# A change to a kernel

A Trainium2 kernel in raw Bass for eight cores. Each change is traced through the code before it is run; then its result is given, and at the end why.

## The inputs

From the reference program:

~~~python
D_MODEL = 2048
BATCH = 8
SEQ = 2048
DEPTH = 1
HEAD_DIM = 64
BLOCK = 128
SWA_WINDOW = 128
SWA_Q_HEADS = (D_MODEL // 2) // HEAD_DIM
SWA_KV_HEADS = max(1, SWA_Q_HEADS // 8)
SWA_GROUP = SWA_Q_HEADS // SWA_KV_HEADS
DIFF_V_DIM = 2 * HEAD_DIM
DIFF_HEADS = (D_MODEL // 2) // DIFF_V_DIM
D_FF = -(-(8 * D_MODEL) // (3 * 256)) * 256
PLE_DIM = 256
EPS = 1e-6
W_SWA_Q = SWA_Q_HEADS * HEAD_DIM
W_SWA_KV = SWA_KV_HEADS * HEAD_DIM
W_DIFF_QK = DIFF_HEADS * 2 * HEAD_DIM
W_DIFF_V = DIFF_HEADS * DIFF_V_DIM
IN_WIDTH = W_SWA_Q + 2 * W_SWA_KV + 2 * W_DIFF_QK + W_DIFF_V
SPLITS = tuple(int(c) for c in np.cumsum([W_SWA_Q, W_SWA_KV, W_SWA_KV, W_DIFF_QK, W_DIFF_QK]))
MIX_WIDTH = W_SWA_Q + W_DIFF_V
kernel_name = "hybrid_swa_sink_diff_attn_block"
def setup_inputs(seed: int = 0) -> dict:
    key = jax.random.key(seed)
    ks = jax.random.split(key, 24)
    f32 = jnp.float32
    def w(k, shape, fan_in):
        return jax.random.normal(k, shape, f32) * (fan_in ** -0.5)
    def gain(k, shape):
        return 1.0 + 0.01 * jax.random.normal(k, shape, f32)
    return {
        "x": jax.random.normal(ks[0], (BATCH, SEQ, D_MODEL), f32),
        "p": jax.random.normal(ks[1], (DEPTH, BATCH, SEQ, PLE_DIM), f32),
        "g_attn": gain(ks[2], (DEPTH, D_MODEL)),
        "w_in": w(ks[3], (DEPTH, D_MODEL, IN_WIDTH), D_MODEL),
        "qn_swa": gain(ks[4], (DEPTH, HEAD_DIM)),
        "kn_swa": gain(ks[5], (DEPTH, HEAD_DIM)),
        "sinks": jax.random.normal(ks[6], (DEPTH, SWA_Q_HEADS), f32),
        "qn_diff": gain(ks[7], (DEPTH, HEAD_DIM)),
        "kn_diff": gain(ks[8], (DEPTH, HEAD_DIM)),
        "lambda_q1": 0.1 * jax.random.normal(ks[9], (DEPTH, HEAD_DIM), f32),
        "lambda_k1": 0.1 * jax.random.normal(ks[10], (DEPTH, HEAD_DIM), f32),
        "lambda_q2": 0.1 * jax.random.normal(ks[11], (DEPTH, HEAD_DIM), f32),
        "lambda_k2": 0.1 * jax.random.normal(ks[12], (DEPTH, HEAD_DIM), f32),
        "g_sub": gain(ks[13], (DEPTH, DIFF_V_DIM)),
        "w_out": w(ks[14], (DEPTH, MIX_WIDTH, D_MODEL), MIX_WIDTH),
        "g_ffn": gain(ks[15], (DEPTH, D_MODEL)),
        "w_gate": w(ks[16], (DEPTH, D_MODEL, D_FF), D_MODEL),
        "w_up": w(ks[17], (DEPTH, D_MODEL, D_FF), D_MODEL),
        "w_down": w(ks[18], (DEPTH, D_FF, D_MODEL), D_FF),
        "g_ple": gain(ks[19], (DEPTH, D_MODEL)),
        "w_ple_gate": w(ks[20], (DEPTH, D_MODEL, D_MODEL), D_MODEL),
        "w_ple_proj": w(ks[21], (DEPTH, PLE_DIM, D_MODEL), PLE_DIM),
        "g_ple_out": gain(ks[22], (DEPTH, D_MODEL)),
    }
~~~

## The kernel

This version passes the check below. Parts that the changes do not touch are left out, as marked.

~~~python
import numpy as np
from contextlib import ExitStack
import concourse.bass as bass
import concourse.mybir as mybir
from concourse.bass_utils import run_bass_kernel_spmd
F32 = mybir.dt.float32
BF16 = mybir.dt.bfloat16
ALU = mybir.AluOpType
AF = mybir.ActivationFunctionType
S = 2048
D = 2048
DFF = 5632
NF = DFF // 128
EPS = 1e-6
NEG = -30000.0
COMPUTE = ('pe', 'act', 'dve', 'pool', 'sp')
class Prog:
    def __init__(self, nc):
        self.nc = nc
        self.engs = {e: [] for e in COMPUTE}
        self.lanes = {e: [] for e in COMPUTE}
        self.res_w = {}
        self.res_r = {}
        self.bar = set()
    def barrier(self):
        self.bar = {(ln, len(lst) - 1) for ln, lst in self.lanes.items() if lst}
    def op(self, eng, fn, reads=(), writes=(), lane=None):
        ln = lane or eng
        if ln not in self.lanes:
            self.lanes[ln] = []
        best = {}
        def need(dl, di):
            if dl not in COMPUTE:
                if dl == ln:
                    return
                di = len(self.lanes[dl]) - 1
            if best.get(dl, -1) < di:
                best[dl] = di
        for r in reads:
            w = self.res_w.get(r)
            if w is not None:
                need(*w)
        for w in writes:
            lw = self.res_w.get(w)
            if lw is not None:
                need(*lw)
            for dl, di in self.res_r.get(w, {}).items():
                need(dl, di)
        for dl, di in self.bar:
            need(dl, di)
        deps = set(best.items())
        idx = len(self.lanes[ln])
        ent = dict(eng=eng, fn=fn, deps=deps, lane=ln, idx=idx, flag=(lane is not None),
                   dma=(lane is not None))
        self.lanes[ln].append(ent)
        self.engs[eng].append(ent)
        for r in reads:
            self.res_r.setdefault(r, {})[ln] = idx
        for w in writes:
            self.res_w[w] = (ln, idx)
            self.res_r[w] = {}
        return (ln, idx)
    def emit(self):
# ... lines 64 to 66 left out
        for eng in COMPUTE:
            for e in self.engs[eng]:
                for (ln, i) in e['deps']:
                    self.lanes[ln][i]['flag'] = True
        for ln, lst in self.lanes.items():
            if lst:
                lst[-1]['flag'] = True
        for ln, lst in self.lanes.items():
            c = 0
            for e in lst:
                if e['flag']:
                    c += 16 if e['dma'] else 1
                e['cnt'] = c
        with ExitStack() as st:
            sems = {}
            for ln, lst in self.lanes.items():
                if lst:
                    sems[ln] = st.enter_context(nc.semaphore("s_" + ln))
            block = st.enter_context(nc.Block())
            totals = {ln: lst[-1]['cnt'] for ln, lst in self.lanes.items() if lst}
            def run(engname, engobj):
                waited = {}
                for e in self.engs[engname]:
                    for (ln, i) in sorted(e['deps']):
                        v = self.lanes[ln][i]['cnt']
                        if waited.get(ln, 0) < v:
                            engobj.wait_ge(sems[ln], v)
                            waited[ln] = v
                    ins = e['fn'](engobj)
                    if e['flag']:
                        ins.then_inc(sems[e['lane']], 16 if e['dma'] else 1)
                if engname == 'sp':
                    for ln, v in totals.items():
                        if waited.get(ln, 0) < v:
                            engobj.wait_ge(sems[ln], v)
            if self.engs['pe']:
                block.tensor(lambda eng: run('pe', eng))
            if self.engs['act']:
                block.scalar(lambda eng: run('act', eng))
            if self.engs['dve']:
                block.vector(lambda eng: run('dve', eng))
            if self.engs['pool']:
                block.gpsimd(lambda eng: run('pool', eng))
            block.sync(lambda eng: run('sp', eng))
C_GATTN, C_GFFN, C_GPLE, C_GPO = 0, 16, 32, 48
C_QNS, C_KNS, C_QND, C_KND, C_GSUB = 64, 65, 66, 67, 68
C_SINK = 69
C_LQ1, C_LK1, C_LQ2, C_LK2 = 77, 141, 205, 269
C_SROW = 333
C_GSROW = 349
NCST = 480
def build_nc():
    nc = bass.Bass("TRN2", target_bir_lowering=False)
    dt_in = lambda n, s, d=F32: nc.dram_tensor(n, s, d, kind="ExternalInput").ap()
    xT = dt_in("xT", [D, S])
    pT = dt_in("pT", [256, S])
    w_in = dt_in("w_in", [17, 128, 16, 256])
    w_out = dt_in("w_out", [8, 128, 16, 256])
    w_gate = dt_in("w_gate", [NF // 2, 128, 16, 256])
    w_up = dt_in("w_up", [NF // 2, 128, 16, 256])
    w_down = dt_in("w_down", [16, 128, NF, 128])
    w_pg = dt_in("w_pg", [8, 128, 16, 256])
    w_pp = dt_in("w_pp", [256, D])
    w_ppT = dt_in("w_ppT", [128, 16, 256])
    cstd = dt_in("cst", [128, NCST])
    tb_swa = dt_in("tb_swa", [128, 4096])
    aug = dt_in("aug", [48, S])
    tb_c = dt_in("tb_c", [128, 256])
    outT = nc.dram_tensor("outT", [D, S], F32, kind="ExternalOutput").ap()
    hbuf = nc.dram_tensor("hbuf", [D, S], F32, kind="Internal").ap()
    ybuf = nc.dram_tensor("ybuf", [D, S], BF16, kind="Internal").ap()
    ubuf = nc.dram_tensor("ubuf", [D, S // 2], BF16, kind="Internal").ap()
    vbuf = nc.dram_tensor("vbuf", [D, S // 2], BF16, kind="Internal").ap()
    ARENA_B = 204 * 1024
    with ExitStack() as st:
        T = lambda name, shape, dt: st.enter_context(nc.sbuf_tensor(name, shape, dt))
        arena = T("arena", [128, ARENA_B // 2], BF16)
        cst = T("cstt", [128, NCST], F32)
        drv = T("drv", [128, 32], F32)
        ones_f = T("ones_f", [128, 128], F32)
        blk_b = T("blk_b", [128, 128], BF16)
        cb = T("cb", [128, 256], BF16)
        est = T("est", [128, 16], F32)
        sm = T("sm", [128, 64], F32)
        psall = st.enter_context(nc.psum_tensor("psall", [128, 4096], F32))
        ps = [psall[:, i * 512:(i + 1) * 512] for i in range(8)]
        p = Prog(nc)
        PSR = ['ps%d' % i for i in range(8)]
        class Arena:
            def __init__(self):
                self.off = 0
            def reset(self):
                self.off = 0
            def alloc(self, shape, dt):
                esz = 2 if dt == BF16 else 4
                n = int(np.prod(shape[1:]))
                nb = n * esz
                assert nb % 4 == 0
# ... lines 165 to 174 left out
        A = Arena()
        def alloc_at(off, shape, dt):
            sv = A.off
            A.off = off
            v = A.alloc(shape, dt)
            A.off = sv
            return v
        def MM(out, lhsT, rhs, start, stop, reads, writes, skip=False):
            p.op('pe', lambda e: e.matmul(out, lhsT=lhsT, rhs=rhs, start=start, stop=stop, skip_group_check=skip),
                 reads, writes)
        def TP(out, in_, reads, writes):
            p.op('pe', lambda e: e.transpose(out, in_, cb[:, 128:256]), list(reads) + ['cb'], writes)
        def psb(i):
            return ps[i].bitcast(BF16)
        smc = [0]
        def sm_next():
            i = smc[0] % 16
            smc[0] += 1
            return sm[:, i * 4:i * 4 + 4], 'sm%d' % i
        def bcast(ap, n):
            return bass.AP(ap.tensor, ap.offset, [list(ap.ap[0]), [1, 4], [0, n]])
        def ACT(out, in_, func, reads, writes, **kw):
            p.op('act', lambda e: e.activation(out=out, in_=in_, func=func, **kw), reads, writes)
        def TT(out, in0, in1, op, reads, writes, eng='dve'):
            p.op(eng, lambda e: e.tensor_tensor(out=out, in0=in0, in1=in1, op=op), reads, writes)
        def STT(out, in0, scalar, in1, op0, op1, reads, writes):
            p.op('dve', lambda e: e.scalar_tensor_tensor(out=out, in0=in0, scalar=scalar, in1=in1, op0=op0, op1=op1),
                 reads, writes)
        def TS(out, in0, s1, s2, op0, op1, reads, writes):
            p.op('dve', lambda e: e.tensor_scalar(out=out, in0=in0, scalar1=s1, scalar2=s2, op0=op0, op1=op1),
                 reads, writes)
        def DMA(eng, out, in_, reads, writes, lane):
            p.op(eng, lambda e: e.dma_start(out=out, in_=in_), reads, writes, lane=lane)
        class Buf:
            def __init__(self, offkb, shape, dt):
                self.off = int(offkb * 1024)
                esz = 2 if dt == BF16 else 4
                self.esz = esz
                self.shape = shape
                self.ap = alloc_at(self.off, shape, dt)
                self.nb = int(np.prod(shape[1:])) * esz
                self.row = int(np.prod(shape[2:])) if len(shape) > 2 else 0
            def pages(self, lo=0, hi=None):
                hi = self.nb // self.esz if hi is None else hi
                a = self.off + lo * self.esz
                z = self.off + hi * self.esz
                return [('pg', i) for i in range(a // 1024, (z + 1023) // 1024)]
            def all(self):
                return self.pages()
            def cols(self, c0, c1):
                return self.ap[:, c0:c1], self.pages(c0, c1)
            def at(self, i, c0=0, c1=None):
                c1 = self.row if c1 is None else c1
                return self.ap[:, i, c0:c1], self.pages(i * self.row + c0, i * self.row + c1)
        class BRing:
            def __init__(self, name, bufs):
                self.name, self.bufs, self.i = name, bufs, 0
            def next(self):
                k = self.i % len(self.bufs)
                self.i += 1
                return self.bufs[k], "d_%s%d" % (self.name, k)
        DMA('sp', cst[:], cstd, [], ['cst'], 'd_cst')
        DMA('pool', cb[:], tb_c, [], ['cb'], 'd_cb')
        maskb = cb[:, 0:128]
        p.op('dve', lambda e: e.memset(ones_f[:], 1.0), [], ['ones_f'])
        p.op('dve', lambda e: e.memset(blk_b[:], 0.0), [], ['blk_b'])
        p.op('dve', lambda e: e.memset(blk_b[0:64, 0:64], 1.0), [], ['blk_b'])
        p.op('dve', lambda e: e.memset(blk_b[64:128, 64:128], 1.0), [], ['blk_b'])
        TS(drv[:, 0:1], cst[:, C_QNS:C_QNS + 1], 0.125, None, ALU.mult, ALU.bypass, ['cst'], ['drv'])
        TS(drv[:, 1:2], cst[:, C_QND:C_QND + 1], 0.125, None, ALU.mult, ALU.bypass, ['cst'], ['drv'])
        lam_b = Buf(118, [128, 128], F32)
        lam_t = lam_b.ap
        TT(lam_t[:, 0:64], cst[:, C_LQ1:C_LQ1 + 64], cst[:, C_LK1:C_LK1 + 64], ALU.mult, ['cst'], lam_b.all())
        TT(lam_t[:, 64:128], cst[:, C_LQ2:C_LQ2 + 64], cst[:, C_LK2:C_LK2 + 64], ALU.mult, ['cst'], lam_b.all())
        p.op('dve', lambda e: e.reduce_sum(out=drv[:, 12:13], in_=lam_t[:, 0:64], axis=mybir.AxisListType.X),
             lam_b.all(), ['drv'])
        p.op('dve', lambda e: e.reduce_sum(out=drv[:, 13:14], in_=lam_t[:, 64:128], axis=mybir.AxisListType.X),
             lam_b.all() + ['drv'], ['drv'])
        ACT(drv[:, 14:16], drv[:, 12:14], AF.Exp, ['drv'], ['drv'])
        ACT(est[:], cst[:, C_SROW:C_SROW + 16], AF.Exp, ['cst'], ['est'])
        TT(drv[:, 3:4], drv[:, 15:16], drv[:, 14:15], ALU.subtract, ['drv'], ['drv'])
        TS(drv[:, 3:4], drv[:, 3:4], -0.2, None, ALU.add, ALU.bypass, ['drv'], ['drv'])
        TS(cst[:, C_GSROW:C_GSROW + 128], cst[:, C_GSROW:C_GSROW + 128], 0.8, None, ALU.mult, ALU.bypass,
           ['cst'], ['gs'])
        XPC = [Buf(142 + 8 * i, [128, 4, 512], F32) for i in range(6)]
        uT = Buf(0, [128, 16, S], BF16)
# ... lines 261 to 264 left out
        tbl = Buf(152, [128, 8, 512], F32)
        yst_r = BRing('yst', [Buf(168 + 4 * i, [128, 4, 512], BF16) for i in range(2)])
        e_r = BRing('e', [Buf(176 + i, [128, 512], BF16) for i in range(6)])
        ta_r = BRing('ta', [Buf(182 + 2 * i, [128, 512], F32) for i in range(3)])
        yk_r = BRing('yk', [Buf(188 + i, [128, 512], BF16) for i in range(2)])
        sqn_r = BRing('sqn', [Buf(190 + 2 * i, [128, 512], F32) for i in range(2)])
        hi_r = BRing('hi', [Buf(194 + i, [128, 512], BF16) for i in range(2)])
        lo_r = BRing('lo', [Buf(196 + i, [128, 512], BF16) for i in range(2)])
        rt_r = BRing('rt', [Buf(198 + 2 * i, [128, 512], F32) for i in range(3)])
        dq = [[Buf(88 + 16 * s_ + 4 * m, [128, S], BF16) for m in range(2)] for s_ in range(2)]
        dk = [[Buf(96 + 16 * s_ + 4 * m, [128, S], BF16) for m in range(2)] for s_ in range(2)]
        vd = [Buf(o, [128, 16, 130], BF16) for o in (142, 147, 120, 125)]
        at_r = BRing('at', [Buf(o, [128, 4, 128], F32) for o in (130, 132)])
        od_r = BRing('od', [Buf(o, [128, 4, 128], F32) for o in (134, 168)])
        sqd_b = Buf(170, [128, 4, 128], F32)
        ytk_r = BRing('ytk', [Buf(o, [128, 4, 128], BF16) for o in (172, 173)])
        ys_r = BRing('ys', [Buf(o, [128, 512], BF16) for o in (174, 175, 182)])
        clk = [0.0]
        dfr = []
        busy = [False]
        def pe(ns):
            clk[0] += ns
            run_dfr()
        def run_dfr(force=False):
            if busy[0]:
                return
            busy[0] = True
            while dfr:
                i = min(range(len(dfr)), key=lambda a: dfr[a][0])
                if dfr[i][0] > clk[0] and not force:
                    break
                dfr.pop(i)[1]()
            busy[0] = False
        def later(ns, fn):
            dfr.append((clk[0] + ns, fn))
        sct = [0]
        pend = set()
        sbo = []
        def sbank():
            if sbo:
                return sbo[0]
            b = sct[0] % 3
            sct[0] += 1
            return b
        fil = []
        crd = [0.0]
        def fill(ns):
            crd[0] += ns
            while fil and crd[0] > 0:
                t0 = clk[0]
                c, fn = fil.pop(0)
                fn()
                pe(c)
                crd[0] -= clk[0] - t0
        def fill_all():
            crd[0] = 0.0
            while fil:
                c, fn = fil.pop(0)
                fn()
                pe(c)
        def fil_cost():
            return sum(c for c, _ in fil) * 1.1
        wtl = {}
        def wload(i, rd=()):
            if i < 17:
                wtl[i] = wB[i % 3]
                DMA('pool', wB[i % 3].ap, w_in[i], rd, wB[i % 3].all(), 'd_wB%d' % (i % 3))
        pct = [0]
        pbanks = [[7, 3, 4, 5, 6]]
        def pbank():
            b = pbanks[0][pct[0] % len(pbanks[0])]
            pct[0] += 1
            assert ('bank', b) not in pend
            return b
        def qk_chunk(wi, c0, tc, dsts, gcol):
            st_ = {}
            out = []
            def mm(k):
                if k == 0:
                    st_['b'] = pbank()
                b = st_['b']
                wap, wpg = wtl[wi].at(k, c0, c0 + 128)
                uap, upg = uT.at(k, tc * 512, tc * 512 + 512)
                assert (k, tc) in normed
                MM(ps[b], wap, uap, k == 0, k == 15, wpg + upg, [PSR[b]])
                if k == 15:
                    post()
            def post():
                b = st_['b']
                for d in dsts:
                    pend.update(d[3])
                pend.add(('bank', b))
                sq, _ = sqn_r.next()
                ACT(sq.ap, ps[b], AF.Square, [PSR[b]], sq.all())
                def split():
                    hi, _ = hi_r.next()
                    lo, _ = lo_r.next()
                    if cast_eng[0] == 'act':
                        ACT(hi.ap, sq.ap, AF.Copy, sq.all(), hi.all())
                    else:
                        p.op('dve', lambda e: e.tensor_copy(out=hi.ap, in_=sq.ap), sq.all(), hi.all())
                    TT(lo.ap, sq.ap, hi.ap, ALU.subtract, sq.all() + hi.all(), lo.all(), eng='pool')
                    def ss():
                        s_ = sbank()
                        rt, _ = rt_r.next()
                        MM(ps[s_], blk_b[:], hi.ap, True, False, ['blk_b'] + hi.all(), [PSR[s_]])
                        MM(ps[s_], blk_b[:], lo.ap, False, True, ['blk_b'] + lo.all(), [PSR[s_]])
                        clk[0] += 432
                        ACT(rt.ap, ps[s_], AF.Ln, [PSR[s_]], rt.all(), scale=1.0 / 64, bias=EPS)
                        ACT(rt.ap, rt.ap, AF.Exp, rt.all(), rt.all(), scale=-0.5)
                        def fin():
                            for (r0, r1, dap, dpg) in dsts:
                                STT(dap, ps[b][r0:r1, :], gcol[r0:r1, :], rt.ap[r0:r1, :], ALU.mult, ALU.mult,
                                    [PSR[b], 'drv', 'cst'] + rt.all(), dpg)
                                pend.difference_update(dpg)
                            pend.discard(('bank', b))
                            if st_.get('after'):
                                st_['after']()
                        later(900, fin)
                    later(T_SS, ss)
                later(T_SPLIT, split)
            for k in range(16):
                out.append((216, lambda k=k: mm(k)))
            return out, st_
        def v_chunk(wi, nb, ncol, tb0, dsts):
            st_ = {}
            out = []
            def mm(i, k):
                if i == 0 and k == 0:
                    st_['b'] = pbank()
                b = st_['b']
                tb = tb0 + i
                uap, upg = uT.at(k, tb * 128, tb * 128 + 128)
                wap, wpg = wtl[wi].at(k, nb, nb + ncol)
                MM(ps[b][:, i * ncol:(i + 1) * ncol], uap, wap, k == 0, k == 15, wpg + upg, [PSR[b]])
                if i == 512 // ncol - 1 and k == 15:
                    src = ps[b].rearrange("p (a b) -> p a b", a=512 // ncol, b=ncol)
                    for (c0, w, dap, dpg) in dsts:
                        p.op('dve', lambda e, dap=dap, sv=src[:, :, c0:c0 + w]: e.tensor_copy(out=dap, in_=sv),
                             [PSR[b]], dpg)
            for i in range(512 // ncol):
                for k in range(16):
                    out.append((ncol * 0.43, lambda i=i, k=k: mm(i, k)))
            return out
        def done(wi):
            return [(0, lambda: wload(wi + 3))]
        def bsub(buf, a0, a1, c0, c1):
            return buf.ap[:, a0:a1, c0:c1], buf.pages(a0 * buf.row, (a1 - 1) * buf.row + c1)
        T_SPLIT, T_SS = 800, 4300
        cast_eng = ['act']
        xv = xT.rearrange("(kc p) s -> p kc s", p=128)
        accD = Buf(104, [128, 512], F32)
        accP = Buf(106, [128, 512], F32)
        sqx_r = BRing('sqx', [Buf(108 + 2 * i, [128, 512], F32) for i in range(4)])
        rtx = Buf(116, [128, 512], F32)
        normed = set()
        def x_load(i, rd=()):
            if i < 16:
                tc, pc = i // 4, i % 4
                b = XPC[i % 6]
                DMA('sp', b.ap, xv[:, pc * 4:(pc + 1) * 4, tc * 512:(tc + 1) * 512], rd, b.all(), 'd_x%d' % (i % 6))
        def stats(tc, pc):
            b = XPC[(tc * 4 + pc) % 6]
            for kk in range(4):
                k = pc * 4 + kk
                xa, xp = b.at(kk)
                acc, eng = (accD, 'dve') if k % 2 == 0 else (accP, 'pool')
                if k < 2:
                    ACT(acc.ap, xa, AF.Square, xp, acc.all())
                else:
                    sq, _ = sqx_r.next()
                    ACT(sq.ap, xa, AF.Square, xp, sq.all())
                    TT(acc.ap, acc.ap, sq.ap, ALU.add, acc.all() + sq.all(), acc.all(), eng=eng)
        def stats_fin(tc):
            s_ = sbank()
            MM(ps[s_], ones_f[:], accD.ap, True, False, ['ones_f'] + accD.all(), [PSR[s_]])
            MM(ps[s_], ones_f[:], accP.ap, False, True, ['ones_f'] + accP.all(), [PSR[s_]])
            ACT(rtx.ap, ps[s_], AF.Ln, [PSR[s_]], rtx.all(), scale=1.0 / D, bias=EPS)
            ACT(rtx.ap, rtx.ap, AF.Exp, rtx.all(), rtx.all(), scale=-0.5)
        def norm_x(tc, k0, k1):
            for k in range(k0, k1):
                normed.add((k, tc))
                i = tc * 4 + k // 4
                xa, xp = XPC[i % 6].at(k % 4)
                ua, up = uT.at(k, tc * 512, tc * 512 + 512)
                STT(ua, xa, cst[:, C_GATTN + k:C_GATTN + k + 1], rtx.ap, ALU.mult, ALU.mult, xp + rtx.all() + ['cst'], up)
                if k % 4 == 3:
                    x_load(i + 6)
        for i in range(4):
            x_load(i)
        x_load(4, XPC[3].all())
        x_load(5, XPC[3].all())
        for g in range(2):
            zr = kpg[g]
            p.op('dve', lambda e, a=zr[0].ap[64:128, :]: e.memset(a, 0.0), [], zr[0].all())
            p.op('dve', lambda e, a=zr[1].ap[0:64, :]: e.memset(a, 0.0), [], zr[1].all())
            p.op('pool', lambda e, a=vag[g].ap[:, :, 64:66]: e.memset(a, 1.0), [], vag[g].all())
        stats(0, 0)
        wload(0, XPC[1].all())
        stats(0, 1)
        stats(0, 2)
        stats(0, 3)
        wload(1, XPC[3].all())
        stats_fin(0)
        norm_x(0, 0, 16)
        wload(2, XPC[4].all())
        for tc in range(4):
            t0, t1 = tc * 512, tc * 512 + 512
            ka, kpg_ = kpg[0][0].cols(t0, t1)
            kb, kpgb = kpg[1][1].cols(t0, t1)
            kc, st_k = qk_chunk(0, 0, tc, [(0, 64, ka[0:64, :], kpg_), (64, 128, kb[64:128, :], kpgb)],
                                cst[:, C_KNS:C_KNS + 1])
            def dup(t0=t0, t1=t1, tc=tc):
                for g, (r0, r1) in ((0, (0, 64)), (1, (64, 128))):
                    sa, sp_ = kpg[g][g].cols(t0, t1)
                    da, dp = kpg[g][1 - g].cols(t0, t1)
                    q0, q1 = (64, 128) if g == 0 else (0, 64)
                    DMA('sp', da[q0:q1, :], sa[r0:r1, :], sp_, dp, 'd_kd%d' % ((tc * 2 + g) % 4))
            st_k['after'] = dup
            jobs = [kc]
            jobs.append(v_chunk(0, 128, 128, tc * 4,
                                [(g * 64, 64) + bsub(vag[g], tc * 4, tc * 4 + 4, 0, 64) for g in range(2)]))
            for qi in range(4):
                qa, qp_ = uq[0].at(qi, t0, t1)
                jobs.append(qk_chunk(1 + qi // 2, (qi % 2) * 128, tc, [(0, 128, qa, qp_)], drv[:, 0:1])[0])
            if tc < 3:
                for pc, dl in enumerate((0, 1500, 5000, 8000)):
                    later(dl, lambda pc=pc, tc=tc: stats(tc + 1, pc))
                later(11500, lambda tc=tc: stats_fin(tc + 1))
                for k in range(16):
                    later(12500 + 600 * k, lambda k=k, tc=tc: norm_x(tc + 1, k, k + 1))
            if tc == 3:
                DMA('sp', tbl.ap, tb_swa.rearrange("p (a b) -> p a b", a=8, b=512), [], tbl.all(), 'd_tbl')
            for ji, jb in enumerate(jobs):
                for c, fn in jb:
                    fn()
                    pe(c)
                if tc == 3 and ji in (1, 3, 5):
                    wload(3 + ji // 2)
        ybuf_v = ybuf.rearrange("(kc p) s -> p kc s", p=128)
        def spread(total, attn, bnd):
            return max(0.0, (total - bnd) / attn)
        pct[0] = 0
        pbanks[0] = [3, 4, 5]
        def swa_group(g):
            total = fil_cost() * 1.0
            ratio = total / (31 * 2 * (216 + 112) + 16 * 240)
            q = []
            ytk = {}
            yst = {}
            def front(n, par, kb):
                s_ = sbank()
                ka, kp_ = kpg[g][par].cols(kb * 128, kb * 128 + 128)
                qa, qp_ = uq[g].ap[:, :, n * 128:(n + 1) * 128], [x for i in range(4) for x in uq[g].at(i, n * 128, n * 128 + 128)[1]]
                assert not pend.intersection(kp_ + qp_)
                MM(ps[s_], ka, qa, True, True, kp_ + qp_, [PSR[s_]])
                ta, _ = ta_r.next()
                tb_, tp = tbl.at((0 if kb == n else 1) * 4 + g * 2 + par)
                TT(ta.ap, ps[s_], tb_, ALU.add, [PSR[s_]] + tp, ta.all())
                et, _ = e_r.next()
                ACT(et.ap, ta.ap, AF.Exp, ta.all(), et.all())
                pe(216)
                fill(ratio * 216)
                return et
            def back(n, par, kb, et):
                ob = 6 + par
                assert ('bank', ob) not in pend
                for i in range(4):
                    ea, ep = et.cols(i * 128, i * 128 + 128)
                    va, vp = vag[g].at(kb, 0, 65)
                    MM(ps[ob][:, i * 128:i * 128 + 65], ea, va, i == 0 and kb == max(n - 1, 0), kb == n, ep + vp,
                       [PSR[ob]], skip=True)
                pe(112)
                fill(ratio * 112)
                if kb != n:
                    return
                O = ps[ob].rearrange("p (a b) -> p a b", a=4, b=128)
                d4, dr = sm_next()
                r4, rr = sm_next()
                TT(d4, O[:, :, 64], est[:, (g * 2 + par) * 4:(g * 2 + par) * 4 + 4], ALU.add, [PSR[ob], 'est'], [dr])
                p.op('dve', lambda e: e.reciprocal(out=r4, in_=d4), [dr], [rr])
                if par == 0:
                    ytk[n] = yk_r.next()[0]
                    assert not pend.intersection(ytk[n].all())
                    pend.update(ytk[n].all())
                yt = ytk[n]
                ya = yt.ap.rearrange("p (a b c) -> p a b c", a=4, b=2, c=64)[:, :, par, :]
                TT(ya, O[:, :, 0:64], bcast(r4, 64), ALU.mult, [PSR[ob], rr], yt.all())
                if par == 1:
                    later(1100, lambda: tpose(n, yt))
            def tpose(n, yt):
                s_ = sbank()
# ... lines 557 to 561 left out
                if n % 4 == 0:
                    yst['t'] = yst_r.next()
                yb, yl = yst['t']
                c0 = (n % 4) * 128
                ACT(yb.ap[:, :, c0:c0 + 128], psb(s_)[:, 0:512].rearrange("p (a b) -> p a b", a=4, b=128), AF.Copy,
                    [PSR[s_]], yb.all())
                if n % 4 == 3:
                    n0 = (n - 3) * 128
                    DMA('sp', ybuf_v[:, g * 4:(g + 1) * 4, n0:n0 + 512], yb.ap, yb.all(),
                        [('ybuf', g * 4 + i, n // 4) for i in range(4)], yl)
            for n in range(16):
                for par in range(2):
                    for kb in ((n - 1, n) if n > 0 else (n,)):
                        q.append((n, par, kb, front(n, par, kb)))
                        if len(q) > 3:
                            back(*q.pop(0))
            while q:
                back(*q.pop(0))
            fill_all()
        for wi in (3, 4):
# ... lines 582 to 588 left out
        def head_set_init(s_, then):
            ts = [dq[s_][0], dk[s_][0], dq[s_][1], dk[s_][1]]
            for i, t in enumerate(ts):
                later(300 + 4500 * i, lambda t=t: p.op('pool', lambda e, a=t.ap: e.memset(a, 0.0), [], t.all()))
            later(300 + 4500 * 4, then)
        def head_aug(h):
            s_ = h % 2
            for m, r in ((0, 64), (1, 0)):
                DMA('pool', dk[s_][m].ap[r:r + 3, :], aug_v[h, 0], [], dk[s_][m].all(), 'd_augk%d' % m)
                DMA('pool', dq[s_][m].ap[r:r + 3, :], aug_v[h, 1], [], dq[s_][m].all(), 'd_augq%d' % m)
        def head_qk(h, wi):
            s_ = h % 2
            out = []
            for tc in range(4):
                for (tl, c0, gc) in ((dq[s_], 0, drv[:, 1:2]), (dk[s_], 128, cst[:, C_KND:C_KND + 1])):
                    d = []
                    for m in range(2):
                        a, pg = tl[m].cols(tc * 512, tc * 512 + 512)
                        d.append((m * 64, m * 64 + 64, a[m * 64:m * 64 + 64, :], pg))
                    out += qk_chunk(wi, c0, tc, d, gc)[0]
            return out + done(wi)
        def pair_v(pr, wi, half):
            out = []
            for j in range(half * 4, half * 4 + 4):
                ds = []
                for hh in range(2):
                    ds.append((hh * 128, 128) + bsub(vd[(pr % 2) * 2 + hh], j * 2, j * 2 + 2, 0, 128))
                out += v_chunk(wi, 0, 256, j * 2, ds)
            if half == 1:
                out += done(wi)
            return out
        def v_ones(pr):
            for hh in range(2):
                t = vd[(pr % 2) * 2 + hh]
                p.op('pool', lambda e, a=t.ap[:, :, 128:130]: e.memset(a, 1.0), [], t.all())
        gsr = cst[:, C_GSROW:C_GSROW + 128]
        gs_bc = bass.AP(gsr.tensor, gsr.offset, [list(gsr.ap[0]), [0, 4], [1, 128]])
        def diff_head(h, direct=None, hook=None, dbl=False):
            slope = 2.0 ** (-(h + 1))
            s_ = h % 2
            V = vd[((h // 2) % 2) * 2 + h % 2]
            BND = 1600.0
            attn = 2 * sum((512 - max(0, j - 4 * c) * 128) * 0.84 for c in range(4) for j in range(4 * c + 4))
            ratio = max(0.0, (fil_cost() - 8 * BND) / attn)
            OB = [(psall[:, b0 * 512:(b0 + 2) * 512].rearrange("p (a b) -> p a b", a=4, b=256), b0) for b0 in (6, 4)]
            q = []
            ats = {}
            def front(c, m, j):
                jk = max(0, j - 4 * c)
                N = 512 - jk * 128
# ... lines 639 to 651 left out
            def back(c, m, j, et):
# ... lines 653 to 655 left out
                PO = [PSR[ob], PSR[ob + 1]]
# ... lines 657 to 662 left out
                N = (4 - jk) * 128
# ... lines 664 to 681 left out
                def fin1():
                    ACT(s4, s4, AF.Ln, [sr], [sr], scale=1.0 / 128, bias=EPS)
                    ACT(s4, s4, AF.Exp, [sr], [sr], scale=-0.5)
                    later(1200, fin2)
                def fin2():
                    yt, _ = ytk_r.next()
                    assert not pend.intersection(yt.all())
                    pend.update(yt.all())
                    TT(od.ap, od.ap, bcast(s4, 128), ALU.mult, od.all() + [sr], od.all())
                    TT(yt.ap, od.ap, gs_bc, ALU.mult, od.all() + ['gs'], yt.all())
                    later(3500, lambda: fin3(yt))
# ... lines 693 to 733 left out
            def gmm(m, k):
                assert ('bank', b) not in pend
                lw, lp = wpT.at(k, m * 128, m * 128 + 128)
                rw, rp = wpT.at(k)
                MM(ps[b][:, m * 256:m * 256 + 256], lw, rw, k == 0, k == 15, lp + rp, [PSR[b]])
            def gev():
                g3 = ps[b].rearrange("p (a b) -> p a b", a=2, b=256)
                p.op('dve', lambda e: e.tensor_copy(out=ghi.ap, in_=g3), [PSR[b]], ghi.all())
                TT(glo.ap, g3, ghi.ap, ALU.subtract, [PSR[b]] + ghi.all(), glo.all())
            def tmm(tc, mt, i):
                kt, gt = i // 2, (ghi, glo)[i % 2]
                gw, gp = gt.at(kt, mt * 128, mt * 128 + 128)
                pa, pp = pT_g.at(kt, tc * 512, tc * 512 + 512)
                MM(ps[b], gw, pa, i == 0, i == 3, gp + pp, [PSR[b]])
            def tev(tc, mt):
                pa, pp = pT_g.at(mt, tc * 512, tc * 512 + 512)
                d = pss[tc] if mt == 0 else ptmp
                TT(d.ap, ps[b], pa, ALU.mult, [PSR[b]] + pp, d.all())
                if mt == 1:
                    TT(pss[tc].ap, pss[tc].ap, ptmp.ap, ALU.add, pss[tc].all() + ptmp.all(), pss[tc].all(), eng='pool')
# ... lines 754 to 767 left out
        VW = {1: 7, 2: 10, 3: 13}
        QW = [5, 8, 9, 11, 12, 14, 15, 16]
# ... lines 770 to 782 left out
        HT = S // 2
# ... lines 784 to 791 left out
        def ldw(ring, src):
            bt, ln = ring.next()
            DMA('pool', bt.ap, src, [], bt.all(), ln)
            return bt
        def ones_rstd(acc_ap, acc_pg, bank, out_ap, out_pg):
            MM(ps[bank][:], ones_f[:], acc_ap, True, True, ['ones_f'] + acc_pg, [PSR[bank]])
            ACT(out_ap, ps[bank][:], AF.Ln, [PSR[bank]], out_pg, scale=1.0 / D, bias=EPS)
            ACT(out_ap, out_ap, AF.Exp, out_pg, out_pg, scale=-0.5)
# ... lines 800 to 814 left out
        def ld_x(i):
            n, pr = i // 2, i % 2
            bt, ln = xc_r.next()
            DMA('sp', bt.ap, xT[n * 128:(n + 1) * 128, pr * HT:(pr + 1) * HT], [], bt.all(), ln)
            xq.append(bt)
# ... lines 820 to 822 left out
        def y_load(k0, k1):
            rd = [('ybuf', k, c) for k in range(k0, k1) for c in range(4)]
            assert all(r in p.res_w for r in rd)
            DMA('sp', yT.ap[:, k0:k1, :], yv[:, k0:k1, :], rd, yT.pages(k0 * S, k1 * S), 'd_yT%d' % (k0 // 2))
        def hook6(c):
            if c == 0:
                wq.append(ldw(wC, w_out[0]))
                for i in range(3):
                    ld_x(i)
        def hook7(c):
            if c == 0:
                for k0 in range(0, 14, 2):
                    y_load(k0, k0 + 2)
            if c == 3:
                y_load(14, 15)
            if c == 1:
                wq.append(ldw(wC, w_out[1]))
# ... lines 840 to 860 left out
                def oproj(k, pr_, bb_):
                    wap, wpg = wt.at(k, (n % 2) * 128, (n % 2) * 128 + 128)
                    for t in range(2):
                        c0 = (2 * pr_ + t) * 512
                        yap, ypg = yT.at(k, c0, c0 + 512)
                        MM(ps[bb_[t]][:], wap, yap, k == 0, k == 15, wpg + ypg, [PSR[bb_[t]]])
# ... lines 867 to 939 left out
            def ld_h1(n):
                bt, ln = h1_r.next()
                DMA('sp', bt.ap, hbuf[n * 128:(n + 1) * 128, hf * HT:(hf + 1) * HT], [('hbuf', n, hf)], bt.all(), ln)
                hq.append((bt, ln))
# ... lines 944 to 1005 left out
        def ld_h3(i):
            n, hf = order[i]
            bt, ln = h3_r.next()
            DMA('sp', bt.ap, hbuf[n * 128:(n + 1) * 128, hf * HT:(hf + 1) * HT], [('hbuf', n, hf)], bt.all(), ln)
            hq.append(bt)
        for i in range(4):
            ld_h3(i)
        for i, (n, hf) in enumerate(order):
# ... lines 1014 to 1031 left out
            for t in range(2):
                for kc in range(2):
                    wap, wpg = wpp.at(kc, n * 128, n * 128 + 128)
                    pap, ppg = pTb.at(kc, hf * HT + t * 512, hf * HT + t * 512 + 512)
                    MM(ps[eb[t]][:], wap, pap, kc == 0, kc == 1, wpg + ppg, [PSR[eb[t]]])
            ht = hq.pop(0)
            ot, ol = o3_r.next()
            for t in range(2):
                ra, rp = rstd2.cols(hf * HT + t * 512, hf * HT + t * 512 + 512)
                r3, r3p = rstd3.cols(hf * HT + t * 512, hf * HT + t * 512 + 512)
                ha, hp = ht.cols(t * 512, t * 512 + 512)
                oa, opg = ot.cols(t * 512, t * 512 + 512)
                sg, _ = sg_r.next()
                tt, _ = tt_r.next()
                TT(sg.ap, ps[gb[t]][:], ra, ALU.mult, [PSR[gb[t]]] + rp, sg.all())
                ACT(sg.ap, sg.ap, AF.Sigmoid, sg.all(), sg.all())
                STT(tt.ap, ps[eb[t]][:], cst[:, C_GPO + n:C_GPO + n + 1], r3, ALU.mult, ALU.mult,
                    [PSR[eb[t]], 'cst'] + r3p, tt.all())
                TT(tt.ap, tt.ap, sg.ap, ALU.mult, sg.all() + tt.all(), tt.all())
                TT(oa, tt.ap, ha, ALU.add, tt.all() + hp, opg, eng='pool')
                if i == 31:
                    DMA('sp', outT[n * 128:(n + 1) * 128, hf * HT + t * 512:hf * HT + t * 512 + 512], oa, opg,
                        [('out', n, hf, t)], ol)
            if i < 31:
                DMA('sp', outT[n * 128:(n + 1) * 128, hf * HT:(hf + 1) * HT], ot.ap, ot.all(), [('out', n, hf)], ol)
        p.emit()
    return nc
def _tables():
    k = np.arange(128, dtype=np.float32)[:, None]
    q = np.arange(128, dtype=np.float32)[None, :]
    sl_swa = np.asarray([2.0 ** (-8.0 * (h + 1) / 16) for h in range(16)], dtype=np.float32)
    sl_d = np.asarray([2.0 ** (-8.0 * (h + 1) / 8) for h in range(8)], dtype=np.float32)
    tb_swa = np.zeros((128, 2, 2, 2, 4, 128), np.float32)
    for kind in range(2):
        dist = (q - k) if kind == 0 else (q - k + 128.0)
        valid = (dist >= 0) & (dist < 128)
        for g in range(2):
            for par in range(2):
                for i in range(4):
                    H = 8 * g + 2 * i + par
                    tb_swa[:, kind, g, par, i, :] = np.where(valid, -sl_swa[H] * dist, NEG).astype(np.float32)
    aug = np.zeros((8, 2, 3, S), np.float32)
    t = np.arange(S)
    for h in range(8):
        aug[h, 0, 0] = sl_d[h] * (t % 128)
# ... lines 1077 to 1080 left out
        aug[h, 1, 2] = -sl_d[h] * 128.0 * ((t // 128) % 4)
    tb_c = np.concatenate([np.where(q - k >= 0, 1.0, 0.0), np.eye(128)], axis=1).astype(np.float32)
    return (tb_swa.reshape(128, 4096), aug.reshape(48, S), tb_c)
def _pack_consts(g_attn, g_ffn, g_ple, g_ple_out, qn_swa, kn_swa, qn_diff, kn_diff, g_sub, sinks, lq1, lk1, lq2, lk2):
    c = np.zeros((128, NCST), np.float32)
    c[:, C_GATTN:C_GATTN + 16] = g_attn.reshape(16, 128).T
    c[:, C_GFFN:C_GFFN + 16] = g_ffn.reshape(16, 128).T
    c[:, C_GPLE:C_GPLE + 16] = g_ple.reshape(16, 128).T
    c[:, C_GPO:C_GPO + 16] = g_ple_out.reshape(16, 128).T
    c[:, C_QNS] = np.tile(qn_swa, 2)
    c[:, C_KNS] = np.tile(kn_swa, 2)
    c[:, C_QND] = np.tile(qn_diff, 2)
    c[:, C_KND] = np.tile(kn_diff, 2)
# ... lines 1094 to 1103 left out
    c[:, C_LQ1:C_LQ1 + 64] = lq1[None, :]
    c[:, C_LK1:C_LK1 + 64] = lk1[None, :]
    c[:, C_LQ2:C_LQ2 + 64] = lq2[None, :]
    c[:, C_LK2:C_LK2 + 64] = lk2[None, :]
    return c
def _blocks(w, nc):
    k, n = w.shape
    return np.ascontiguousarray(w.reshape(k // 128, 128, n // nc, nc).transpose(2, 1, 0, 3))
def _w_in_cols():
    r = lambda a, n: list(range(a, a + n))
    cols = r(1024, 256) + r(0, 1024)
    qk = lambda h: r(1280 + h * 128, 128) + r(2304 + h * 128, 128)
    vv = lambda pr: r(3328 + pr * 256, 256)
    cols += vv(0) + qk(0) + vv(1) + qk(1) + qk(2) + vv(2) + qk(3) + qk(4) + vv(3) + qk(5) + qk(6) + qk(7)
    return np.asarray(cols)
def kernel(x, p, g_attn, w_in, qn_swa, kn_swa, sinks, qn_diff, kn_diff,
           lambda_q1, lambda_k1, lambda_q2, lambda_k2, g_sub, w_out,
           g_ffn, w_gate, w_up, w_down, g_ple, w_ple_gate, w_ple_proj, g_ple_out):
    f = lambda a: np.ascontiguousarray(np.asarray(a, dtype=np.float32))
    x = f(x)
    p = f(p)
    cst = _pack_consts(f(g_attn)[0], f(g_ffn)[0], f(g_ple)[0], f(g_ple_out)[0], f(qn_swa)[0], f(kn_swa)[0],
                       f(qn_diff)[0], f(kn_diff)[0], f(g_sub)[0], f(sinks)[0], f(lambda_q1)[0], f(lambda_k1)[0],
                       f(lambda_q2)[0], f(lambda_k2)[0])
    tb_swa, aug, tb_c = _tables()
    shared = {
        "w_in": _blocks(f(w_in)[0][:, _w_in_cols()], 256), "w_out": _blocks(f(w_out)[0], 256), "w_gate": _blocks(f(w_gate)[0], 256),
        "w_up": _blocks(f(w_up)[0], 256), "w_down": _blocks(f(w_down)[0], 128),
        "w_pg": _blocks(f(w_ple_gate)[0], 256), "w_pp": f(w_ple_proj)[0],
        "w_ppT": _blocks(np.ascontiguousarray(f(w_ple_proj)[0].T), 256)[0],
        "cst": cst, "tb_swa": tb_swa, "aug": aug, "tb_c": tb_c,
    }
    in_maps = []
    for b in range(8):
        m = dict(shared)
        m["xT"] = np.ascontiguousarray(x[b].T)
        m["pT"] = np.ascontiguousarray(p[0, b].T)
        in_maps.append(m)
    nc = build_nc()
    res = run_bass_kernel_spmd(nc, in_maps, core_ids=list(range(8)))
    out = np.stack([np.ascontiguousarray(np.asarray(r["outT"]).T) for r in res.results], axis=0)
    return out.astype(np.float32)
~~~

## The check

Each version is built for the chip and then run in the instruction-level simulator with its race detector on. The run must end, and the outputs must be finite and agree with the reference within bounds. A version can fail by a data race, a semaphore race, a deadlock, NaN or inf, wrong values, a read of memory that it has not written, or a refusal by the build. The simulator fills memory that was never written with NaN and refuses most reads of bytes that still belong to an earlier tile. The race detector takes semaphore waits and drains, with what follows from them, as order. Queue order serves between TensorE's matmuls and transposes, except in the row-tile case below; on another engine it does not order a compute instruction's write after an earlier compute instruction's read, whatever the distance. It also counts as data races, when nothing orders them, two engines on one PSUM bank and 32-partition quadrant, reads included; two matmuls from different row tiles of one tiling mode into one bank and quadrant; and two Pool instructions in which different Q7 cores both read or both write the same 16 partitions, the cores being counted from each operand's start partition. A wait on an engine's compute instruction covers its earlier compute instructions. Most reads of SBUF or PSUM bytes last written under another tensor's name are refused, padding included.

## Change 1, to the kernel above

~~~diff
--- before.py
+++ after.py
@@ -119,6 +119,7 @@
     nc = bass.Bass("TRN2", target_bir_lowering=False)
     dt_in = lambda n, s, d=F32: nc.dram_tensor(n, s, d, kind="ExternalInput").ap()
     xT = dt_in("xT", [D, S])
+    xN = dt_in("xN", [S, D // 2])
     pT = dt_in("pT", [256, S])
     w_in = dt_in("w_in", [17, 128, 16, 256])
     w_out = dt_in("w_out", [8, 128, 16, 256])
@@ -298,12 +299,13 @@
         def later(ns, fn):
             dfr.append((clk[0] + ns, fn))
         sct = [0]
+        NSB = [2]
         pend = set()
         sbo = []
         def sbank():
             if sbo:
                 return sbo[0]
-            b = sct[0] % 3
+            b = sct[0] % NSB[0]
             sct[0] += 1
             return b
         fil = []
@@ -435,6 +437,45 @@
                     sq, _ = sqx_r.next()
                     ACT(sq.ap, xa, AF.Square, xp, sq.all())
                     TT(acc.ap, acc.ap, sq.ap, ALU.add, acc.all() + sq.all(), acc.all(), eng=eng)
+        xn_r = BRing('xn', [Buf(112 + 4 * i, [128, 1024], F32) for i in range(2)])
+        sqh_r = BRing('sqh', [Buf(108 + 2 * i, [128, 512], F32) for i in range(2)])
+        dgx = Buf(106, [128, 4, 128], F32)
+        xnq = []
+        def xn_load(tc, b):
+            t, ln = xn_r.next()
+            DMA('sp', t.ap, xN[tc * 512 + b * 128:tc * 512 + b * 128 + 128, :], [], t.all(), ln)
+            xnq.append(t)
+        ssx = {}
+        def stats_tok(tc, b):
+            if b == 0:
+                ssx[tc] = sm_next()
+            s4, sr = ssx[tc]
+            t = xnq.pop(0)
+            ACT(t.ap, t.ap, AF.Square, t.all(), t.all() + [sr], accum_out=s4[:, b:b + 1])
+            if b < 2:
+                xn_load(tc, b + 2)
+            elif tc < 3:
+                xn_load(tc + 1, b - 2)
+        def stats_feat(tc, pc):
+            b = XPC[(tc * 4 + pc) % 6]
+            for kk in range(4):
+                xa, xp = b.at(kk)
+                if pc == 0 and kk == 0:
+                    ACT(accD.ap, xa, AF.Square, xp, accD.all())
+                else:
+                    sq, _ = sqh_r.next()
+                    ACT(sq.ap, xa, AF.Square, xp, sq.all())
+                    TT(accD.ap, accD.ap, sq.ap, ALU.add, accD.all() + sq.all(), accD.all())
+        def stats_end(tc):
+            s4, sr = ssx[tc]
+            idn = cb[:, 128:256]
+            idb = bass.AP(idn.tensor, idn.offset, [list(idn.ap[0]), [0, 4], [1, 128]])
+            TT(dgx.ap, bcast(s4, 128), idb, ALU.mult, [sr, 'cb'], dgx.all())
+            rt, _ = rt_r.next()
+            MM(ps[2], ones_f[:], accD.ap, True, False, ['ones_f'] + accD.all(), [PSR[2]])
+            MM(ps[2], ones_f[:], dgx.ap.rearrange("p a b -> p (a b)"), False, True, ['ones_f'] + dgx.all(), [PSR[2]])
+            ACT(rt.ap, ps[2], AF.Ln, [PSR[2]], rt.all(), scale=1.0 / D, bias=EPS)
+            ACT(ps[2], rt.ap, AF.Exp, rt.all(), [PSR[2]], scale=-0.5)
         def stats_fin(tc):
             s_ = sbank()
             MM(ps[s_], ones_f[:], accD.ap, True, False, ['ones_f'] + accD.all(), [PSR[s_]])
@@ -447,7 +488,10 @@
                 i = tc * 4 + k // 4
                 xa, xp = XPC[i % 6].at(k % 4)
                 ua, up = uT.at(k, tc * 512, tc * 512 + 512)
-                STT(ua, xa, cst[:, C_GATTN + k:C_GATTN + k + 1], rtx.ap, ALU.mult, ALU.mult, xp + rtx.all() + ['cst'], up)
+                if tc == 0:
+                    STT(ua, xa, cst[:, C_GATTN + k:C_GATTN + k + 1], rtx.ap, ALU.mult, ALU.mult, xp + rtx.all() + ['cst'], up)
+                else:
+                    STT(ua, ps[2], cst[:, C_GATTN + k:C_GATTN + k + 1], xa, ALU.mult, ALU.mult, xp + [PSR[2], 'cst'], up)
                 if k % 4 == 3:
                     x_load(i + 6)
         for i in range(4):
@@ -456,8 +500,8 @@
         x_load(5, XPC[3].all())
         for g in range(2):
             zr = kpg[g]
-            p.op('dve', lambda e, a=zr[0].ap[64:128, :]: e.memset(a, 0.0), [], zr[0].all())
-            p.op('dve', lambda e, a=zr[1].ap[0:64, :]: e.memset(a, 0.0), [], zr[1].all())
+            later(3000 + 6000 * g, lambda z=zr[0]: p.op('pool', lambda e: e.memset(z.ap[64:128, :], 0.0), [], z.all()))
+            later(6000 + 6000 * g, lambda z=zr[1]: p.op('pool', lambda e: e.memset(z.ap[0:64, :], 0.0), [], z.all()))
             p.op('pool', lambda e, a=vag[g].ap[:, :, 64:66]: e.memset(a, 1.0), [], vag[g].all())
         stats(0, 0)
         wload(0, XPC[1].all())
@@ -488,9 +532,14 @@
                 qa, qp_ = uq[0].at(qi, t0, t1)
                 jobs.append(qk_chunk(1 + qi // 2, (qi % 2) * 128, tc, [(0, 128, qa, qp_)], drv[:, 0:1])[0])
             if tc < 3:
-                for pc, dl in enumerate((0, 1500, 5000, 8000)):
-                    later(dl, lambda pc=pc, tc=tc: stats(tc + 1, pc))
-                later(11500, lambda tc=tc: stats_fin(tc + 1))
+                if tc == 0:
+                    xn_load(1, 0)
+                    xn_load(1, 1)
+                for pc, dl in enumerate((0, 1500)):
+                    later(dl, lambda pc=pc, tc=tc: stats_feat(tc + 1, pc))
+                for b in range(4):
+                    later(4000 + 1900 * b, lambda b=b, tc=tc: stats_tok(tc + 1, b))
+                later(11500, lambda tc=tc: stats_end(tc + 1))
                 for k in range(16):
                     later(12500 + 600 * k, lambda k=k, tc=tc: norm_x(tc + 1, k, k + 1))
             if tc == 3:
@@ -506,6 +555,7 @@
             return max(0.0, (total - bnd) / attn)
         pct[0] = 0
         pbanks[0] = [3, 4, 5]
+        NSB[0] = 3
         def swa_group(g):
             total = fil_cost() * 1.0
             ratio = total / (31 * 2 * (216 + 112) + 16 * 240)
@@ -1137,6 +1187,7 @@
     for b in range(8):
         m = dict(shared)
         m["xT"] = np.ascontiguousarray(x[b].T)
+        m["xN"] = np.ascontiguousarray(x[b][:, 1024:])
         m["pT"] = np.ascontiguousarray(p[0, b].T)
         in_maps.append(m)
     nc = build_nc()
~~~

### Trace

1. The diff, hunk by hunk.
- New DRAM input `xN` [2048, 1024] F32.
- `NSB = [2]`; `sbank()` cycles over banks 0, 1 instead of 0, 1, 2.
- New buffers: `xn_r` at 112 and 116 KiB (4 KiB each), `sqh_r` at 108 and 110 KiB, `dgx` at 106 KiB; lanes `d_xn0`, `d_xn1`; new `xn_load`, `stats_tok`, `stats_feat`, `stats_end`; bank 2 holds the rstd.
- `norm_x` for tc > 0 reads `ps[2]` as in0 and `xa` as in1.
- The four `kpg` zero memsets move from VectorE to Pool and are deferred by 3000, 6000, 9000, 12000.
- tc loop: `xn_load(1, 0..1)`, `stats_feat` for pc 0, 1, four `stats_tok`, `stats_end`.
- `NSB[0] = 3` before `swa_group`.
- Host: `xN = x[b][:, 1024:]`.

2. Is the sum of squares complete? `stats_feat` with pc 0, 1 covers k = 0..7, features 0..1023, into `accD`. `stats_tok` gives `s4[p, b]` = sum over features 1024..2047 of token tc·512 + b·128 + p. `dgx[p, a, c] = s4[p, a]·I[p, c]`; the ones matmul gives column a·128 + c the value `s4[c, a]`, the right token. First matmul has start True, second False: one group in bank 2. The sum is complete.

3. `xnq` order: loads (1,0), (1,1); `stats_tok(1,0)` pops (1,0) and loads (1,2) into xn0; b=1 loads (1,3); b=2 loads (2,0); b=3 loads (2,1). For tc = 3, b = 2, 3 load nothing. Each reload writes `t.all()` and waits on the ACT that read those pages.

4. Aliasing. xn0 (pages 112–115) overlies `sqx_r` slots 2, 3; xn1 (116–119) overlies `rtx` and `lam_b`; `dgx` overlies `accP`. `xn_load(1, 1)` is traced after `norm_x(0, 0, 16)`, whose STTs list `rtx.all()` as reads, so the DMA waits on VectorE. All are views of `arena`, and every access lists pages.

5. Bank 2. `pbanks` is [7, 3, 4, 5, 6] and `sbank` gives 0, 1; `stats_fin(0)` takes bank 0. The Exp ACT writes fp32 to PSUM, legal for ScalarE. The STT has one PSUM tensor input. The norm STTs wait on that ACT; the next `stats_end` matmul waits on them through `res_r['ps2']`. `assert (k, tc) in normed` forces all tc = 3 norms before `NSB[0] = 3`. No two engines share the bank unordered.

6. Does the `s4` slot survive? `sm_next` has 16 slots; the printed tc loop calls it only in `stats_tok`, once per tc. Slots 0, 1, 2 are used, each column written by `accum_out` before `stats_end` reads `sr`.

7. The deferred memsets. Each `z.all()` names whole pages across all partitions, so its trace position matters against `fin` and `dup`. Clock in tc = 0: `kc` runs 16 × 216; `post` fires at 3240; `split` is due 4040; `kc` ends at 3456; `v_chunk` adds 64 × 55.04 to about 6979; `ss` is due near 8360; `fin` near 9800.
- 3000: memset `kpg[0][0][64:128]`.
- 6000: memset `kpg[0][1][0:64]`.
- 9000: memset `kpg[1][0][64:128]`.
- about 9800: `fin` writes `kpg[0][0][0:64]` and `kpg[1][1][64:128]`; `dup` writes `kpg[0][1][64:128]` and `kpg[1][0][0:64]`.
- 12000: memset `kpg[1][1][0:64]`.
The last comes after `fin` and `dup`, but touches partitions 0:64, disjoint from the data in 64:128, and waits on the STT and on lane `d_kd1`. No data is erased. `z=zr[0]` binds correctly. Pool-to-Pool order among them holds only where pages are shared; the operands differ in tensor bytes.

8. Pool core overlap. The detector counts two Pool instructions where different Q7 cores both write the same 16 partitions, cores counted from the start partition. Memset `[64:128]` starts at 64: core 0 writes partitions 64–79. Memset `[0:64]` covers 0–63: no common partition with it. But the `vag` memsets, the `stats(0)` TT on `accP` and the `lo` subtract start at partition 0 with 128 partitions: core 4 writes 64–79. So a different core writes the same 16 partitions. Before the change every printed Pool compute instruction started at partition 0; this offset is new.

9. Is the 3000 memset on `kpg[0][0][64:128]` ordered against its Pool neighbours? Its deps come only from the `kpg[0][0]` pages. The VectorE memset that wrote them first is gone; no printed earlier access to them exists, and the `kpg` offsets are in lines 261 to 264, left out. Before it on Pool: the `cb` load, `vag[0]`, `vag[1]` memsets, the `accP` adds, `wload` DMAs. If `kpg[0][0]` has no prior page history, there is no wait at all. The Trainium skill, GPSIMD Engine Reference, states that consecutive Pool instructions are no barrier between Q7 cores.

10. After it: the next Pool compute instruction, past the 3000 memset, is the `lo` TT from `split` at about 4040: `TT(lo.ap, sq.ap, hi.ap, ..., eng='pool')`, 128 partitions from 0. Its deps are ACT (`sq`, `hi`) and the first use of `lo_r` slot 0, pages 196. Does any chain pass through the memset? The ACT Square waits on PE `kc` matmuls, which wait on uT and `wload(0)`; none waits on the Pool lane at the memset's index, since nothing reads `kpg[0][0]` until `fin`. So memset (core 0, partitions 64–79) and TT (core 4, partitions 64–79) both write, unordered. The same holds for the 9000 memset against the next `lo` subtract, from the first q chunk.

11. Doubt: the rule as stated names partitions, not bytes. If it demanded overlapping bytes, `kpg` and `lo` would not meet; the statement lists it as an extra race beyond ordinary overlap, and overlapping two reads would be no hazard otherwise, which points to a partition-level rule. The left-out attention code cannot be checked for a counter-example.

12. Remaining places. Removed waits: `stats(tc+1, 2..3)` no longer read XPC pieces; the norm STTs still list `xp` and wait on `d_x`. Deferred timing: norms end at 12500 + 9000 = 21500 against about 20800 plus the 432 bumps per tc; delays are unchanged from before, and `stats_end` adds no clock, as `stats_fin` added none. Bank rotation changes no clock. `rt_r` gains one user per tc; an `rt` from `ss` is held about 900 until `fin`, and with three slots `stats_end` takes a different one. Lanes `d_xn0/1` have one DMA in flight each, ordered via the ACT read.

13. Weighing. Values, banks and semaphores close. The open finding is step 10: Pool memsets starting at partition 64 run unordered beside full-width Pool writes, with different cores on partitions 64–127. It stands on every schedule, early in tc = 0. The forecast is a data race, with a pass possible if the rule needs shared bytes.

Verdict before the run: it fails with a data race (chance of passing: 35 in 100).

### Result

The version failed with a data race.

~~~text
RaceCondition: Serialization hazard (Pool instruction with Q7 core 4 writing SBUF partitions 64-79 then Pool instruction with Q7 core 0 writing SBUF partitions 64-79): the earlier instruction is Pool instruction #15 and engine Pool is only synchronized with Pool instructions through #14 when the current instruction issues; two Q7 cores both reading, or both writing, the same 16 SBUF partitions at the same time can corrupt data and hang the Pool engine (seen on trn2 hardware). Make the Pool engine wait for the earlier instruction's completion before it issues the current one.
Earlier instruction:
I-28478 :  PL TensorTensor out=[dt.float32@arena_set+27136:[[52224, 128], [1, 512]]] in=[dt.float32@arena_set+27136:[[52224, 128], [1, 512]], dt.float32@arena_set+28160:[[52224, 128], [1, 512]]] op=AluOpType.add  update:S[s_pool]++1
Current instruction:
I-28483 :  PL Memset out=[dt.bfloat16@arena_set+6746112:[[104448, 64], [1, 2048]]] mode=Const constant=0  update:S[s_pool]++1
~~~

## Trying a fix

Steps 8 and 9 found it: the first message pairs an `accP` add, Pool instruction #15, core 4 on partitions 64-79, with the deferred `zr[0]` memset, core 0 there. A repair can start that memset at partition 0; the g = 1 memset has the same slip.

~~~diff
--- before.py
+++ after.py
@@ -501,5 +501,5 @@
         for g in range(2):
             zr = kpg[g]
-            later(3000 + 6000 * g, lambda z=zr[0]: p.op('pool', lambda e: e.memset(z.ap[64:128, :], 0.0), [], z.all()))
+            later(3000 + 6000 * g, lambda z=zr[0]: p.op('pool', lambda e: e.memset(z.ap, 0.0), [], z.all()))
             later(6000 + 6000 * g, lambda z=zr[1]: p.op('pool', lambda e: e.memset(z.ap[0:64, :], 0.0), [], z.all()))
             p.op('pool', lambda e, a=vag[g].ap[:, :, 64:66]: e.memset(a, 1.0), [], vag[g].all())
~~~

Every printed Pool compute operand then starts at partition 0, so core and partitions agree. Widening could erase keys, but these memsets are due at 3000 and 9000, while the first `fin` is due no earlier than 3240 + 800 + 4300 + 432 + 900 = 9672, and deferred work runs in due order. `z.all()` already orders the later writers. A second fault hidden behind the early stop, in the bank 2 statistics or the left-out lines, remains the main risk. Chance of passing: 84 in 100.

The patched version passed the check.

The run confirms that full-width `zr[0]` memsets pass; the patched version was not run on a chip. The patch cures the fault, keeps both memsets deferred on Pool and adds no wait. It gives up freedom of placement: widened, they also zero partitions 0-63, so both must stay ahead of the keys written there: `fin` writes them into `kpg[0][0]`, and `dup`, which `fin` calls, copies them into `kpg[1][0]`. The first `fin` is due at 9672 or later. Widening at g = 1 was not tested alone. No other printed place needs mending.

## Why change 1 failed

The rule comes from the message and the check: two Q7 cores, counted from each operand's start partition, must not both read or both write the same 16 partitions unordered, whatever the bytes. Before the change these memsets ran on VectorE and every printed Pool compute instruction started at partition 0. `Prog.op` derives waits from shared names, and these two share none. The message reports corruption and hangs on trn2.

The trace in hindsight. Steps 8 and 9 decided it; step 9 listed the `accP` adds as unordered predecessors. Step 13 ranked the later `lo` pair of step 10 instead. That pair was not reached by the failing run, and the patched version lacks it.

Step 7 is false at "only where pages are shared": the 12000 memset follows the 9000 one through `d_kd1`, whose DMA writes `kpg[1][0]`. Step 10 is loose at "nothing reads `kpg[0][0]` until `fin`": `fin` writes it, and `dup` is the first reader.

The result settles step 11: partitions decide, shared bytes are not needed. Steps 4, 8 and 9 rested on left-out lines (`alloc`, the `vag` shape, the `kpg` offsets).

To carry over. When an instruction moves to Pool, count the Q7 cores from the start partition of each operand. Where a Pool instruction before or after it reads the same 16 partitions that it reads, or writes the same 16 that it writes, through a different core, check for a wait between the two. A tracker keyed on shared pages adds no such wait directly between buffers that share no page.
